# A change to a kernel

A Trainium2 kernel in raw Bass. Each change is traced through the code before it is run; then its result is given, and at the end why.

## The inputs

From the reference program:

~~~python
D_MODEL = 1024
BATCH = 1
SEQ = 1024
DEPTH = 1
CTX_LEN = 256
GRID_W = 64
POOL_WIDTH = D_MODEL
POOL_GROUPS = 4
POOL_GROUP_DIM = POOL_WIDTH // POOL_GROUPS
POOL_WINDOWS = (2, 4, 8, 16)
N_HEADS = 16
QK_NOPE = 128
QK_ROPE = 64
V_DIM = 128
Q_LORA = 256
KV_LORA = 128
MLA_WIDTH = N_HEADS * V_DIM
ROPE_THETA = 10000.0
Q_BLOCK = 128
NORM_EPS = 1e-6
IN_SPLITS = (POOL_WIDTH, POOL_WIDTH, Q_LORA, KV_LORA + QK_ROPE, MLA_WIDTH, D_MODEL, D_MODEL)
IN_WIDTH = sum(IN_SPLITS)
kernel_name = "hybrid_pool_mla_prefix_dit_block"
_drawn_inputs = setup_inputs
def setup_inputs(seed: int = 0) -> dict:
    key = jax.random.key(seed)
    ks = jax.random.split(key, 20)
    f32 = jnp.float32
    n = lambda k, shape, s: jax.random.normal(k, shape, f32) * s
    return {
        "x": n(ks[0], (BATCH, SEQ, D_MODEL), 1.0),
        "c": n(ks[1], (BATCH, D_MODEL), 1.0),
        "ctx": n(ks[2], (BATCH, CTX_LEN, D_MODEL), 1.0),
        "c_ctx": n(ks[3], (D_MODEL,), 1.0),
        "ada_w": n(ks[4], (DEPTH, D_MODEL, 3 * D_MODEL), D_MODEL ** -0.5),
        "ada_b": n(ks[5], (DEPTH, 3 * D_MODEL), 0.02),
        "norm_g": 1.0 + n(ks[6], (DEPTH, D_MODEL), 0.05),
        "w_in": n(ks[7], (DEPTH, D_MODEL, IN_WIDTH), D_MODEL ** -0.5),
        "b_gate": n(ks[8], (DEPTH, 2 * D_MODEL), 0.02),
        "w_pool": n(ks[9], (DEPTH, POOL_GROUPS, POOL_GROUP_DIM, POOL_GROUP_DIM), POOL_GROUP_DIM ** -0.5),
        "pool_scale": 1.0 + n(ks[10], (DEPTH, POOL_WIDTH), 0.1),
        "q_norm_g": 1.0 + n(ks[11], (DEPTH, Q_LORA), 0.05),
        "w_qb": n(ks[12], (DEPTH, Q_LORA, N_HEADS * (QK_NOPE + QK_ROPE)), Q_LORA ** -0.5),
        "kv_norm_g": 1.0 + n(ks[13], (DEPTH, KV_LORA), 0.05),
        "w_kvb": n(ks[14], (DEPTH, KV_LORA, N_HEADS * (QK_NOPE + V_DIM)), KV_LORA ** -0.5),
        "w_proj_pool": n(ks[15], (DEPTH, POOL_WIDTH, D_MODEL), POOL_WIDTH ** -0.5),
        "w_proj_mla": n(ks[16], (DEPTH, MLA_WIDTH, D_MODEL), MLA_WIDTH ** -0.5),
        "w_out": n(ks[17], (DEPTH, D_MODEL, D_MODEL), D_MODEL ** -0.5),
        "final_g": 1.0 + n(ks[18], (D_MODEL,), 0.05),
    }
def setup_inputs(seed=0):
    import zlib
    import numpy as np
    out = dict(_drawn_inputs(seed))
    spreads = {}
    factors = {'ctx': 8.0,
     'ada_b': 4.093,
     'norm_g': 2.679,
     'b_gate': 8.0,
     'q_norm_g': 8.0,
     'kv_norm_g': 8.0}
    for name, (base, spread) in spreads.items():
        noise = np.random.default_rng([zlib.crc32(name.encode()), seed]).standard_normal(out[name].shape)
        drawn = base * np.exp(spread * noise) if base else spread * noise
        out[name] = __import__('jax').numpy.asarray(drawn.astype(out[name].dtype))
    for name, factor in factors.items():
        out[name] = (out[name] * factor).astype(out[name].dtype)
    return out
~~~

## The kernel

This version passes the check below. Parts that the changes do not touch are left out, as marked.

~~~python
from contextlib import ExitStack
import concourse.bass as bass
from concourse import mybir
F32 = mybir.dt.float32
F32R = mybir.dt.float32r
BF16 = mybir.dt.bfloat16
ACT = mybir.ActivationFunctionType
ALU = mybir.AluOpType
AX_X = mybir.AxisListType.X
P = 128
D = 1024
KT = D // P
SEQ = 1024
CTX = 256
XT = SEQ // P
CT = CTX // P
KEYS = SEQ + CTX
NKT = KEYS // P
HALF = 512
NHALF = SEQ // HALF
QT = HALF // P
# ... lines 22 to 24 left out
ROPE = 64
RH = ROPE // 2
VD = 128
QL = 256
QLT = QL // P
KVL = 128
LORA = QL + KVL + ROPE
MLA = HEADS * VD
WINDOWS = (2, 4, 8, 16)
GROUPS = len(WINDOWS)
PAD = max(WINDOWS) // 2
UW = SEQ + 2 * PAD
EPS = 1e-6
SCALE = float(NOPE + ROPE) ** -0.5
O_U = 0
O_GP = O_U + D
O_QA = O_GP + D
# ... lines 42 to 45 left out
R_ADAB, R_NG, R_BG, R_PS, R_QG, R_C, R_CC, R_END = 0, 24, 32, 48, 56, 58, 66, 74
# ... lines 47 to 52 left out
def loaded_as(nc, ctx, raw_name, name, shape):
    with nc.sbuf_tensor(raw_name, shape, F32) as raw:
        pass
    return raw, ctx.enter_context(nc.sbuf_tensor(name, shape, F32R))
# ... lines 57 to 81 stand in the diff
        rst = sb("rst", [P, XT + CT])
        rstd = sb("rstd", [P, XT + CT])
        lms = sb("lms", [P, XT + CT, 2])
        lsd = sb("lsd", [P, XT + CT, 2])
        lrs = sb("lrs", [P, XT + CT, 2])
# ... lines 87 to 93 left out
        def pb(name):
            return ctx.enter_context(nc.psum_tensor(name, [P, 512], F32))
        ps_ada = pb("ps_ada")
        ps_x = [pb("ps_x0"), pb("ps_x1")]
        ps_p = [pb("ps_p0"), pb("ps_p1")]
# ... lines 99 to 119 stand in the diff
        xn_rdy = sem("xn_rdy")
        x_ps = sem("x_ps")
        hH_rdy = sem("hH_rdy")
        ht_rdy = sem("ht_rdy")
        hL_rdy = sem("hL_rdy")
        wlH_rdy = sem("wlH_rdy")
        wlL_rdy = sem("wlL_rdy")
        p_ps = sem("p_ps")
# ... lines 128 to 137 left out
        block = ctx.enter_context(nc.Block())
        def x_tile(t):
            return k.x[t * P:(t + 1) * P, :] if t < XT else k.ctx[(t - XT) * P:(t - XT + 1) * P, :]
        def hslice(g, ft):
            t0, n = GT[g]
# ... lines 143 to 208 stand in the diff
                n = 2 * t if t < XT else 2 * XT + (t - XT)
                if t < XT:
                    act.wait_ge(lms_rdy, n) if n else None
                    nc.scalar.activation(junk[:, 0:QL], ps[:, 0:QL], ACT.Square, scale=QL ** -0.5,
                                         accum_out=lms[:, t, 0:1]).then_inc(lms_rdy, 1)
# ... lines 214 to 218 left out
                nc.scalar.activation(junk[:, 0:KVL], ps[:, c0:c0 + KVL], ACT.Square, scale=KVL ** -0.5,
                                     accum_out=lms[:, t, 1:2]).then_inc(lms_rdy, 1)
# ... lines 221 to 223 left out
            def latent_hi(t):
# ... lines 225 to 228 left out
                nc.scalar.activation(krH[:, t % 2, :, :], kr[:, t % 2, :].unsqueeze(1).to_broadcast([P, 2, ROPE]),
                                     ACT.Copy).then_inc(latH_rdy, 1)
            def latent_T_hi(t):
                act.wait_ge(t_ps, t + 1)
                c = slice(t * P, (t + 1) * P)
                if t < XT:
                    for i in range(QLT):
                        nc.scalar.activation(k.qnH[:, i, c], ps_t[:, i * P:(i + 1) * P], ACT.Copy,
# ... lines 237 to 251 stand in the diff
                    latent_T_hi(t - 1)
                latent_hi(t)
            latent_T_hi(XT + CT - 1)
        @block.vector
        def _(dve):
            nc.vector.memset(k.eps[:], EPS)
            dve.wait_ge(vt_ps, 1)
            nc.vector.tensor_copy(k.vt[:, 0:R_END], ps_v[:, 0:R_END]).then_inc(vt_rdy, 1)
            dve.wait_ge(th_rdy, 1)
            nc.vector.scalar_tensor_tensor(out=cond[:].rearrange("p a j -> p j a"),
# ... lines 262 to 267 stand in the diff
                t0, n = GT[g]
                dve.wait_ge(rst_rdy, g + 1)
# ... lines 270 to 276 stand in the diff
                    i = KT * g + ft
                    dve.wait_ge(x_ps, i + 1)
                    dve.wait_ge(hH_rdy, i + 1)
                    if i >= 2:
                        dve.wait_ge(hL_rdy, i - 1)
                    _, _, n = hslice(g, ft)
# ... lines 283 to 288 stand in the diff
                ps = ps_p[s]
                c0 = QL if t < XT else 0
                dve.wait_ge(lsd_rdy, t + 1)
# ... lines 292 to 295 left out
                if t < XT:
# ... lines 297 to 304 left out
                if t < XT:
# ... lines 306 to 313 left out
                    nc.vector.tensor_tensor(kr[:, s, RH:ROPE], rp1[:, s, RH:ROPE], rp2[:, s, RH:ROPE],
                                            ALU.add).then_inc(lat_rdy, 1)
# ... lines 316 to 318 left out
            def latents_lo(t):
# ... lines 320 to 322 left out
                nc.vector.tensor_tensor(krL[:, s, :, :], kr[:, s, :].unsqueeze(1).to_broadcast([P, 2, ROPE]),
                                        krH[:, s, :, :].bitcast(F32), ALU.subtract).then_inc(latL_rdy, 1)
            def latents_T_lo(t):
                c = slice(t * P, (t + 1) * P)
                dve.wait_ge(tH_rdy, t + 1)
                if t < XT:
                    for i in range(QLT):
                        nc.vector.scalar_tensor_tensor(out=k.qnL[:, i, c], in0=ps_t[:, i * P:(i + 1) * P],
                                                       scalar=k.qgs[:, i:i + 1], in1=k.qnH[:, i, c].bitcast(F32),
                                                       op0=ALU.mult, op1=ALU.subtract)
# ... lines 333 to 340 stand in the diff
            dve.wait_ge(mod_rdy, 1)
            nc.vector.scalar_tensor_tensor(out=gain[:], in0=mod[:, KT:2 * KT, :], scalar=1.0,
                                           in1=k.vt[:, R_NG:R_NG + KT].unsqueeze(2).to_broadcast([P, KT, 2]),
# ... lines 344 to 365 stand in the diff
                for ft in range(KT):
                    i = KT * g + ft
                    pool.wait_ge(ht_rdy, i + 1)
# ... lines 369 to 415 stand in the diff
                if t:
                    pe.wait_ge(tL_rdy, t)
                if t < XT:
                    for i in range(QLT):
                        nc.tensor.transpose(ps_t[:, i * P:(i + 1) * P], qn[:, s, i * P:(i + 1) * P], k.ident[:])
                nc.tensor.transpose(ps_t[:, 2 * P:3 * P], cn[:, s, :], k.ident[:])
                nc.tensor.transpose(ps_t[:, 3 * P:4 * P], krH[:, s, :, :].rearrange("p a b -> p (a b)").bitcast(F32),
# ... lines 423 to 452 stand in the diff
    GP0 = G0 + GROUPS * (G_PER + 1)
    MM0, MP0, PA0 = GP0 + KT, GP0 + 2 * KT, GP0 + 3 * KT
    UNITS = PA0 + KT
# ... lines 456 to 460 left out
    assert UNITS % 2 == 0 and GM % 4 == 0 and G_USES % 4 == 0
    with ExitStack() as ctx:
        def sb(name, shape, dt=F32):
# ... lines 464 to 470 stand in the diff
        dH = sb("dH", [P, 2, SEQ], F32R)
        dL = sb("dL", [P, 2, SEQ], F32R)
        pA = sb("pA", [P, UW])
        pB = sb("pB", [P, UW])
# ... lines 475 to 482 stand in the diff
        half_ps = sem("half_ps")
# ... lines 484 to 489 stand in the diff
        win = sem("win")
        d_rdy = sem("d_rdy")
        dH_rdy = sem("dH_rdy")
        dL_rdy = sem("dL_rdy")
# ... lines 494 to 497 left out
        block = ctx.enter_context(nc.Block())
        def w_cols(c0):
            return k.w_in[:, bass.ds(c0, P)].rearrange("(a p) n -> p a n", p=P)
        @block.sync
# ... lines 502 to 509 stand in the diff
                    load(b, w_cols((2 * i + b) * P + O_U))
            for g in range(GROUPS):
                if g:
                    sp.wait_ge(d_rdy, 2 * g)
                sp.dma_start(inv[:], k.pool_inv[g:g + 1, :].to_broadcast([P, SEQ])).then_inc(inv_in, 16)
                n = G0 + (G_PER + 1) * g
                with sp.Fori(0, G_PER // 2) as i:
                    for b in range(2):
                        sp.wait_ge(wL_rdy, 2 * i + (n + b - 1))
                        load((n + b) % 2, w_cols((2 * i + (G_PER * g + b)) * P + O_GM))
                n += G_PER
# ... lines 521 to 531 stand in the diff
                for h in range(2):
                    sp.wait_ge(ev_dve, 4 * i + (MMM + 2 * b + h - 1))
                    sp.dma_start(th[:, h, :], k.thp_d[bass.ds(2 * i + b, 1), :, h * HALF:(h + 1) * HALF]
                                 .rearrange("a p n -> p (a n)")).then_inc(thp_in[h], 16)
            for b in range(2):
                sp.wait_ge(wL_rdy, PA0 + b - 1)
# ... lines 538 to 540 left out
            with sp.Fori(0, KT // 2 - 1) as i:
                for b in range(2):
                    pool_tanh(i, b)
                    sp.wait_ge(wL_rdy, 2 * i + (PA0 + b + 1))
# ... lines 545 to 548 left out
        def _(pool):
            def split(slot, n):
# ... lines 551 to 568 stand in the diff
                        m = GM + G_USES * g + 2 * q + h
                        act.wait_ge((half_ps, used)[h], (KT + (G_PER + 3) * g, G0 + (G_PER + 1) * g)[h] + q + 1)
                        if g or q:
                            act.wait_ge(ev_dve, m - 1 if q else m - 5)
                        nc.scalar.activation(th[:, h, :], bank[m % 4][:], ACT.Tanh, scale=0.5).then_inc(th_rdy, 1)
# ... lines 574 to 583 left out
            with act.Fori(0, KT // 2) as i:
                for b in range(2):
                    for h in range(2):
                        act.wait_ge((half_ps, used)[h], 2 * i + ((GPH, GP0)[h] + b + 1))
                        act.wait_ge(ev_dve, 4 * i + (GPM + 2 * b + h - 1))
                        nc.scalar.activation(th[:, h, :], bank[2 * b + h][:], ACT.Tanh, scale=0.5).then_inc(th_rdy, 1)
            act.wait_ge(zp_rdy, 2 * KT)
            for seg, (dst, bg) in enumerate(((k.th_d, KT), (k.thp_d, 0))):
                for j in range(KT):
                    for h in range(2):
                        r = seg * 2 * KT + 2 * j + h
                        act.wait_ge((half_ps, used)[h], (GPH, GP0)[h] + (seg + 1) * KT + j + 1)
# ... lines 596 to 601 left out
            for kt in range(KT):
                nc.scalar.activation(k.hH[:, kt, :], up[:, kt, PAD:PAD + SEQ], ACT.Copy).then_inc(zpH_rdy, 1)
# ... lines 604 to 608 left out
                                      .rearrange("a p n -> p (a n)"), ob[:, h, :]).then_inc(stored[h], 16)
            for h in range(2):
# ... lines 611 to 616 stand in the diff
                    for h in range(2):
                        dve.wait_ge((half_ps, used)[h], 2 * i + (b + 1))
# ... lines 619 to 621 left out
            def pool_tile(g, j):
# ... lines 623 to 626 left out
                for lvl in range(g + 1):
# ... lines 628 to 633 left out
                    nc.vector.tensor_tensor(dst[:, lo:hi], src[:, lo - shift:hi - shift],
                                            src[:, lo + right:hi + right], ALU.add).then_inc(win, 1)
# ... lines 636 to 639 left out
                nc.vector.tensor_tensor(oth[:, 0:SEQ], cur[:, PAD:PAD + SEQ], inv[:], ALU.mult).then_inc(win, 1)
# ... lines 641 to 646 left out
            for g in range(GROUPS):
                for q in range(G_PER):
                    for h in range(2):
                        m = GM + G_USES * g + 2 * q + h
                        gi = G_PER * g + q
                        dve.wait_ge(th_rdy, 2 * gi + h + 1)
# ... lines 653 to 657 left out
                    if q in (1, 2):
                        j = 2 * g + q - 1
                        dve.wait_ge(dH_rdy, j + 1)
                        nc.vector.tensor_tensor(dL[:, q - 1, :], (pA if g % 2 else pB)[:, 0:SEQ],
                                                dH[:, q - 1, :].bitcast(F32), ALU.subtract).then_inc(dL_rdy, 1)
                        dve.wait_ge(dL_rdy, j + 1)
# ... lines 664 to 667 left out
                for dt in range(2):
                    for h in range(2):
# ... lines 670 to 672 left out
                        nc.vector.tensor_scalar(up[:, 2 * g + dt, PAD + h * HALF:PAD + (h + 1) * HALF], bank[m % 4][:],
                                                k.vt[:, R_PS + 2 * g + dt:R_PS + 2 * g + dt + 1], None,
                                                ALU.mult).then_inc(ev_dve, 1)
            for h in range(2):
                dve.wait_ge(stored[h], 16 * HEADS)
            with dve.Fori(0, KT // 2) as i:
                for b in range(2):
                    for h in range(2):
                        a = 2 * b + h
                        dve.wait_ge(th_rdy, 4 * i + (2 * HEADS + a + 1))
                        nc.vector.scalar_tensor_tensor(out=ob[:, h, :], in0=th[:, h, :], scalar=1.0,
                                                       in1=bank[a][:], op0=ALU.add, op1=ALU.mult).then_inc(ev_dve, 1)
                        dve.wait_ge(ev_dve, 4 * i + (GPM + a + 1))
                        t = up[:, bass.ds(2 * i + b, 1), PAD + h * HALF:PAD + (h + 1) * HALF]
# ... lines 687 to 695 stand in the diff
                        a = 2 * b + h
                        dve.wait_ge((half_ps, used)[h], 2 * i + ((GPH, GP0)[h] + 3 * KT + b + 1))
                        dve.wait_ge(thp_in[h], 32 * i + 16 * (b + 1))
                        dve.wait_ge(stored[h], 32 * i + 16 * (HEADS + 2 * KT + b))
                        nc.vector.scalar_tensor_tensor(out=ob[:, h, :], in0=th[:, h, :], scalar=1.0,
                                                       in1=bank[a][:], op0=ALU.add, op1=ALU.mult).then_inc(ev_dve, 1)
        @block.tensor
        def _(pe):
            def unit(slot, n, b0, free=None, free_at=0):
                pe.wait_ge(wL_rdy, n + 1)
# ... lines 706 to 721 left out
            for g in range(GROUPS):
# ... lines 723 to 727 left out
                pe.wait_ge(wL_rdy, n + 1)
                pe.wait_ge(dL_rdy, 2 * g + 2)
                for dt in range(2):
                    for h in range(2):
                        pe.wait_ge(ev_dve, m + 2 * dt + h - 3)
                        for kt in range(2):
                            w = slice(kt * 2 * P + dt * P, kt * 2 * P + (dt + 1) * P)
                            c = slice(h * HALF, (h + 1) * HALF)
                            last = mm3(nc, bank[2 * dt + h][:], wH[:, n % 2, w], wL[:, n % 2, w], dH[:, kt, c],
                                       dL[:, kt, c], kt == 0, kt == 1)
                        last.then_inc(used if dt and h else half_ps, 1)
            units(GP0, ev_dve, GPM - 3)
            pe.wait_ge(ev_dve, MMM)
            for b in range(2):
                unit(b, MM0 + b, 2 * b)
# ... lines 743 to 748 stand in the diff
                for h in range(2):
                    w, c = slice(kt * P, (kt + 1) * P), slice(h * HALF, (h + 1) * HALF)
                    last = mm3(nc, bank[h][:], wH[:, 0, w], wL[:, 0, w], k.hH[:, kt, c], k.hL[:, kt, c],
# ... lines 752 to 766 left out
    last = kind == "last"
# ... lines 768 to 794 left out
def stage_attention(nc, k):
# ... lines 796 to 798 left out
    with ExitStack() as ctx:
        def sb(name, shape, dt=F32):
            return ctx.enter_context(nc.sbuf_tensor(name, shape, dt))
        def sem(name):
            return ctx.enter_context(nc.semaphore(name))
# ... lines 804 to 945 left out
        def _(pool):
# ... lines 947 to 960 left out
            def rotate(r, at):
                pool.wait_ge(cs_in, 32 * r + 32)
                pool.wait_ge(sw_rdy, r + 1)
                nc.gpsimd.tensor_tensor(sw[:], sw[:], cs[:, 1, :], ALU.mult).then_inc(sn_rdy, 1)
                pool.wait_ge(m_free, at)
                pool.wait_ge(sn_rdy, r + 1)
                nc.gpsimd.tensor_tensor(t1[:], t1[:], sw[:], ALU.add).then_inc(tq_rdy, 1)
# ... lines 968 to 999 left out
        def _(act):
# ... lines 1001 to 1034 left out
            def exponent(u, j, qt):
# ... lines 1036 to 1038 left out
                nc.scalar.activation(E[:, j % 2, qt, :], ps_s[:, 0:KEYS], ACT.Exp, bias=nm[:, j % 2, qt:qt + 1],
                                     accum_out=sums[:, j % 2, qt:qt + 1]).then_inc(e_rdy, 1)
# ... lines 1041 to 1119 left out
        def _(dve):
            def lo(out, x, hi):
                return nc.vector.tensor_tensor(out, x, hi.bitcast(F32), ALU.subtract)
            def small(name, at, b, half=0, slot=0, hi=None, unit=None):
# ... lines 1124 to 1132 left out
                elif name == "R":
                    dve.wait_ge(m_ps, at + 1)
                    dve.wait_ge(sg_in, 16 * (unit + 1))
                    nc.vector.tensor_tensor(sg[:], sg[:], ps[:], ALU.mult).then_inc(m_free, 1)
                elif name == "o":
                    dve.wait_ge(m_ps, at + 1)
                    dve.wait_ge(m_free, at)
                    nc.vector.scalar_tensor_tensor(out=sg[:], in0=ps[:], scalar=0.5, in1=sg[:], op0=ALU.mult,
                                                   op1=ALU.mult).then_inc(m_free, 1)
                else:
# ... lines 1143 to 1145 left out
                    nc.vector.tensor_tensor(t, t, ps[:], ALU.add).then_inc(m_free, 1)
# ... lines 1147 to 1402 left out
def stage_output(nc, k):
    with ExitStack() as ctx:
        def sb(name, shape, dt=F32):
            return ctx.enter_context(nc.sbuf_tensor(name, shape, dt))
        def sem(name):
            return ctx.enter_context(nc.semaphore(name))
# ... lines 1409 to 1412 left out
        junk = sb("junk4", [P, D], BF16)
# ... lines 1414 to 1442 left out
        def _(sp):
# ... lines 1444 to 1450 left out
            sp.dma_start(fg[:], k.final_g.to_broadcast([P, D])).then_inc(fg_in, 16)
# ... lines 1452 to 1458 left out
            sp.wait_ge(res_rdy, XT)
            sp.dma_start(k.out[(XT - 1) * P:XT * P, :], res[:, (XT - 1) % 2, :]).then_inc(out_done[(XT - 1) % 2], 16)
            for b in range(2):
                sp.wait_ge(out_done[b], 16 * XT // 2)
# ... lines 1463 to 1469 left out
        def _(act):
            for kt in range(KT):
                act.wait_ge(wo_in[kt % 2], 16 * (kt // 2 + 1))
                nc.scalar.activation(woH[:, kt, :], wo_raw[:, kt, :], ACT.Copy).then_inc(woH_rdy, 1)
                act.wait_ge(y_rdy, kt + 1)
                nc.scalar.activation(yH[:, kt, :], k.yacc[:, kt, :], ACT.Copy).then_inc(yH_rdy, 1)
            for t in range(XT):
# ... lines 1477 to 1479 left out
                nc.scalar.activation(junk[:], res[:, t % 2, :], ACT.Square, accum_out=fsq[:, t, 0:1]).then_inc(sq_rdy, 1)
# ... lines 1481 to 1484 left out
        def _(dve):
            for kt in range(KT):
                t = k.yacc[:, kt, :]
                dve.wait_ge(br_in[kt % 2], 32 * (kt // 2 + 1))
                nc.vector.scalar_tensor_tensor(out=t, in0=th_in[:, kt, :], scalar=1.0, in1=t, op0=ALU.add,
                                               op1=ALU.mult).then_inc(br_step, 1)
                dve.wait_ge(br_step, kt + 1)
                nc.vector.tensor_tensor(t, t, yp_in[:, kt, :], ALU.add).then_inc(y_rdy, 1)
                dve.wait_ge(yH_rdy, kt + 1)
                nc.vector.tensor_tensor(yL[:, kt, :], t, yH[:, kt, :].bitcast(F32), ALU.subtract).then_inc(yL_rdy, 1)
# ... lines 1495 to 1499 left out
            for t in range(XT):
# ... lines 1501 to 1517 left out
                nc.vector.scalar_tensor_tensor(out=res[:, t % 2, :], in0=res[:, t % 2, :], scalar=fsq[:, t, 2:3],
                                               in1=fg[:], op0=ALU.mult, op1=ALU.mult).then_inc(res_rdy, 1)
        @block.tensor
        def _(pe):
            for h in range(2):
                for f in range(QT):
                    ft = h * QT + f
# ... lines 1525 to 1546 left out
def build_program(nc, k):
    with ExitStack() as ctx:
        def sb(name, shape, dt=F32):
            return ctx.enter_context(nc.sbuf_tensor(name, shape, dt))
        k.ident = sb("ident", [P, P])
        k.vt = sb("vt", [P, R_END])
        k.eps = sb("eps", [P, 1])
# ... lines 1554 to 1559 stand in the diff
            k.qnH = lat("qnH", [P, QLT, SEQ])
            k.qnL = lat("qnL", [P, QLT, SEQ])
# ... lines 1562 to 1564 left out
            k.k2L = lat("k2L", [P, KEYS])
            k.ctokH = lat("ctokH", [P, NKT, KVL])
# ... lines 1567 to 1573 stand in the diff
            stage_attention(nc, k)
        stage_output(nc, k)
def rope_tables():
    import numpy as np
    half = ROPE // 2
    inv = (1.0 / (np.float32(10000.0) ** (np.arange(0, half, 2, dtype=np.float32) / np.float32(half)))).astype(np.float32)
    t = np.arange(SEQ)
    ang = np.concatenate([(t // 64).astype(np.float32)[:, None] * inv, (t % 64).astype(np.float32)[:, None] * inv], axis=1)
# ... lines 1582 to 1623 left out
~~~

## The check

Each version is built for the chip and then run in the instruction-level simulator with its race detector on. The run must end, and the outputs must be finite and agree with the reference within bounds. A version can fail by a data race, a semaphore race, a deadlock, NaN or inf, wrong values, a read of memory that it has not written, or a refusal by the build. The simulator fills memory that was never written with NaN and refuses most reads of bytes that still belong to an earlier tile.

## Change 1, to the kernel above

~~~diff
--- before.py
+++ after.py
@@ -57,25 +57,29 @@
 def stage_tokens(nc, k):
     GT = [(0, QT), (QT, QT), (XT, CT)]
     NG = len(GT)
+    XS = 6
+    AS = 4
+    assert XT + CT - XS == GT[0][1]
     with ExitStack() as ctx:
         def sb(name, shape, dt=F32):
             return ctx.enter_context(nc.sbuf_tensor(name, shape, dt))
         def sem(name):
             return ctx.enter_context(nc.semaphore(name))
         vecs = sb("vecs", [R_END, P])
-        xs = sb("xs", [P, QT, D])
+        xs = sb("xs", [P, XS, D])
         junk = sb("junk", [P, D], BF16)
-        ada = sb("ada", [P, 2, 2 * D])
         wlH = sb("wlH", [P, KT, LORA], F32R)
-        wlL = sb("wlL", [P, KT, LORA], F32R)
-        hcH = sb("hcH", [P, KT, CTX], F32R)
+        wl_raw, wlL = loaded_as(nc, ctx, "wl_raw", "wlL", [P, KT, LORA])
+        vec4, hcH = loaded_as(nc, ctx, "vec4", "hcH", [P, KT, CTX])
         hcL = sb("hcL", [P, KT, CTX], F32R)
         htmp = sb("htmp", [P, 2, HALF])
         kcos = sb("kcos", [P, XT, RH])
         ksin = sb("ksin", [P, XT, RH])
         kvg = sb("kvg", [P, KVL])
         condT = sb("condT", [P, 2 * KT])
-        cond = sb("cond", [P, KT, 2])
+        cond = k.cond
+        cond4 = sb("cond4", [P, KT, 4], F32R)
+        sel = sb("sel", [4, 2])
         mod = sb("mod", [P, 2 * KT, 2])
         gain = sb("gain", [P, KT, 2])
         ssq = sb("ssq", [P, XT + CT])
@@ -99,21 +103,26 @@
         ps_t = pb("ps_t")
         ps_u = pb("ps_u")
         ps_v = pb("ps_v")
+        ps_row = [ps_p[0], ps_p[1], ps_t, ps_u]
         vec_in = sem("vec_in")
         tab_in = sem("tab_in")
-        ada_in = [sem("ada_in0"), sem("ada_in1")]
-        gate_in = [sem("gate_in0"), sem("gate_in1")]
-        x_in = [sem(f"x_in{j}") for j in range(QT)]
+        ada_in = [sem(f"ada_in{j}") for j in range(AS)]
+        x_in = [sem(f"x_in{j}") for j in range(XS)]
         wl_in = sem("wl_in")
         vt_ps = sem("vt_ps")
         vt_rdy = sem("vt_rdy")
         th_rdy = sem("th_rdy")
         cond_rdy = sem("cond_rdy")
         ada_used = sem("ada_used")
-        gate_used = sem("gate_used")
+        cond4H_rdy = sem("cond4H_rdy")
+        cond4_rdy = sem("cond4_rdy")
+        adaH_rdy = sem("adaH_rdy")
+        adaL_rdy = sem("adaL_rdy")
+        row_act = sem("row_act")
+        row_dve = sem("row_dve")
+        ada_ps = sem("ada_ps")
         mod_rdy = sem("mod_rdy")
         gain_rdy = sem("gain_rdy")
-        gate_rdy = sem("gate_rdy")
         ssq_rdy = sem("ssq_rdy")
         rst_rdy = sem("rst_rdy")
         rstd_rdy = sem("rstd_rdy")
@@ -143,66 +152,77 @@
             if t0 < XT:
                 return k.hH[:, ft, t0 * P:(t0 + n) * P], k.hL[:, ft, t0 * P:(t0 + n) * P], n * P
             return hcH[:, ft, :], hcL[:, ft, :], n * P
+        def ada_slot(t, kt):
+            s = kt % AS
+            return t[:, 2 * s:2 * s + 2, :].rearrange("p a b -> p (a b)")
         @block.sync
         def _(sp):
             rows = [(k.c, R_C), (k.c_ctx, R_CC), (k.ada_b, R_ADAB), (k.norm_g, R_NG), (k.b_gate, R_BG),
                     (k.pool_scale, R_PS), (k.q_norm_g, R_QG)]
+            def ada_rows(kt):
+                if kt >= AS:
+                    sp.wait_ge(ada_used, kt - AS + 1)
+                sp.dma_start(ada_slot(k.h_raw, kt), k.ada_w[kt * P:(kt + 1) * P, 0:2 * D]).then_inc(ada_in[kt % AS], 16)
+            def tokens(t):
+                sp.dma_start(xs[:, t % XS, :], x_tile(t)).then_inc(x_in[t % XS], 16)
+            ada_rows(0)
             sp.dma_start(k.ident[:], k.ident_d).then_inc(vec_in, 16)
             for v, r in rows:
                 sp.dma_start(vecs[r:r + v.shape[0], :], v).then_inc(vec_in, 16)
-            for kt in range(KT):
-                if kt >= 2:
-                    sp.wait_ge(ada_used, kt - 1)
-                sp.dma_start(ada[:, kt % 2, :], k.ada_w[kt * P:(kt + 1) * P, 0:2 * D]).then_inc(ada_in[kt % 2], 16)
-                if kt < QT:
-                    sp.dma_start(xs[:, kt, :], x_tile(kt)).then_inc(x_in[kt], 16)
+            ada_rows(1)
+            for t in (0, 1):
+                tokens(t)
+            ada_rows(2)
+            for t in (2, 3):
+                tokens(t)
+            for kt in range(3, KT):
+                ada_rows(kt)
+            sp.dma_start(wl_raw[:], k.w_in[:, O_QA:O_QA + LORA].rearrange("(a p) n -> p a n", p=P)).then_inc(wl_in, 16)
+            for t in range(QT, XS):
+                tokens(t)
             sp.dma_start(kcos[:], k.kcos_d.rearrange("(t p) d -> p t d", p=P)).then_inc(tab_in, 16)
             sp.dma_start(ksin[:], k.ksin_d.rearrange("(t p) d -> p t d", p=P)).then_inc(tab_in, 16)
             sp.dma_start(kvg[:], k.kv_norm_g.to_broadcast([P, KVL])).then_inc(tab_in, 16)
-            sp.wait_ge(ada_used, KT)
-            sp.dma_start(ada[:].rearrange("p a b -> p (a b)")[:, 0:KT * LORA].rearrange("p (a b) -> p a b", a=KT),
-                         k.w_in[:, O_QA:O_QA + LORA].rearrange("(a p) n -> p a n", p=P)).then_inc(wl_in, 16)
-            for g in range(1, NG):
-                sp.wait_ge(x_ps, KT * g)
-                for j in range(GT[g][1]):
-                    sp.dma_start(xs[:, j, :], x_tile(GT[g][0] + j)).then_inc(x_in[j], 16)
-            sp.wait_ge(wlL_rdy, KT)
-            for kp in range(KT // 2):
-                if kp >= 2:
-                    sp.wait_ge(gate_used, kp - 1)
-                sp.dma_start(ada[:, kp % 2, :].rearrange("p (a b) -> p a b", a=2),
-                             k.ada_w[2 * kp * P:2 * (kp + 1) * P, 2 * D:3 * D].rearrange("(a p) n -> p a n", p=P)
-                             ).then_inc(gate_in[kp % 2], 16)
+            sp.wait_ge(x_ps, KT)
+            for t in range(XS, XT + CT):
+                tokens(t)
+            for n in range(2):
+                sp.dma_start(k.wst[:, n, :].rearrange("p (a n) -> p a n", a=KT),
+                             k.w_in[:, O_U + n * P:O_U + (n + 1) * P].rearrange("(a p) n -> p a n", p=P)
+                             ).then_inc(k.w_in_sem[n], 16)
         @block.scalar
         def _(act):
-            act.wait_ge(vt_rdy, 1)
-            nc.scalar.activation(condT[:], k.vt[:, R_C:R_END], ACT.Tanh, scale=0.5).then_inc(th_rdy, 1)
-            def token_stats(g):
+            def ada_hi(kt):
+                act.wait_ge(ada_in[kt % AS], 16 * (kt // AS + 1))
+                nc.scalar.activation(ada_slot(k.hH, kt), ada_slot(k.h_raw, kt), ACT.Copy).then_inc(adaH_rdy, 1)
+            def square(t):
+                act.wait_ge(x_in[t % XS], 16 * (t // XS + 1))
+                if t:
+                    act.wait_ge(ssq_rdy, t)
+                nc.scalar.activation(junk[:], xs[:, t % XS, :], ACT.Square, accum_out=ssq[:, t:t + 1]
+                                     ).then_inc(ssq_rdy, 1)
+            def root(g):
                 t0, n = GT[g]
-                for j in range(n):
-                    act.wait_ge(x_in[j], 16 * (g + 1))
-                    if t0 + j > 0:
-                        act.wait_ge(ssq_rdy, t0 + j)
-                    nc.scalar.activation(junk[:], xs[:, j, :], ACT.Square,
-                                         accum_out=ssq[:, t0 + j:t0 + j + 1]).then_inc(ssq_rdy, 1)
                 act.wait_ge(ssq_rdy, t0 + n)
                 nc.scalar.activation(rst[:, t0:t0 + n], ssq[:, t0:t0 + n], ACT.Sqrt, scale=1.0 / D,
                                      bias=k.eps[:, 0:1]).then_inc(rst_rdy, 1)
+            def token_stats(g):
+                t0, n = GT[g]
+                for t in range(t0, t0 + n):
+                    square(t)
+                root(g)
             def modulate(g):
                 if g == 0:
                     act.wait_ge(gain_rdy, 1)
+                    act.wait_ge(wl_in, 16)
                 for ft in range(KT):
                     act.wait_ge(x_ps, KT * g + ft + 1)
                     hi, _, n = hslice(g, ft)
                     j = int(g == NG - 1)
                     nc.scalar.activation(hi, ps_x[ft % 2][:, 0:n], ACT.Identity, scale=gain[:, ft, j:j + 1],
                                          bias=mod[:, ft, j:j + 1]).then_inc(hH_rdy, 1)
-            def w_lora():
-                act.wait_ge(wl_in, 16)
-                st = ada[:].rearrange("p a b -> p (a b)")
-                for kt in range(KT):
-                    nc.scalar.activation(wlH[:, kt, :], st[:, kt * LORA:(kt + 1) * LORA], ACT.Copy
-                                         ).then_inc(wlH_rdy, 1)
+                    if g == 0:
+                        nc.scalar.activation(wlH[:, ft, :], wl_raw[:, ft, :], ACT.Copy).then_inc(wlH_rdy, 1)
             def latent_stats(t):
                 act.wait_ge(p_ps, t + 1)
                 ps = ps_p[t % 2]
@@ -237,15 +257,32 @@
                                              scale=k.qgs[:, i:i + 1])
                 nc.scalar.activation(k.k2H[:, c], ps_t[:, 3 * P:4 * P], ACT.Copy)
                 nc.scalar.activation(k.cH[:, c], ps_t[:, 2 * P:3 * P], ACT.Copy).then_inc(tH_rdy, 1)
-            token_stats(0)
+            ada_hi(0)
+            act.wait_ge(vt_rdy, 1)
+            nc.scalar.activation(condT[:], k.vt[:, R_C:R_END], ACT.Tanh, scale=0.5).then_inc(th_rdy, 1)
+            act.wait_ge(cond_rdy, 1)
+            nc.scalar.activation(cond4[:, :, 0:2], cond[:], ACT.Copy).then_inc(cond4H_rdy, 1)
+            ada_hi(1)
+            for t in (0, 1):
+                square(t)
+            ada_hi(2)
+            for t in (2, 3):
+                square(t)
+            root(0)
+            for kt in range(3, KT):
+                ada_hi(kt)
+            act.wait_ge(ada_used, KT)
+            for c in range(2):
+                last = nc.scalar.activation(vec4[0:4, :, :].rearrange("p a b -> p (a b)")[:, c * HALF:(c + 1) * HALF],
+                                            ps_row[c][0:4, :], ACT.Copy)
+            last.then_inc(row_act, 1)
             modulate(0)
-            w_lora()
+            token_stats(1)
             for t in range(XT + CT):
                 if t == 2:
-                    token_stats(1)
                     modulate(1)
-                if t == 6:
                     token_stats(2)
+                if t == 5:
                     modulate(2)
                 latent_stats(t)
                 if t:
@@ -262,6 +299,10 @@
                                            in0=condT[:].rearrange("p (j a) -> p j a", j=2), scalar=1.0,
                                            in1=k.vt[:, R_C:R_END].rearrange("p (j a) -> p j a", j=2),
                                            op0=ALU.add, op1=ALU.mult).then_inc(cond_rdy, 1)
+            nc.vector.tensor_tensor(sel[:], k.ident[0:4, 0:2], k.ident[0:4, 2:4], ALU.add)
+            dve.wait_ge(cond4H_rdy, 1)
+            nc.vector.tensor_tensor(cond4[:, :, 2:4], cond[:], cond4[:, :, 0:2].bitcast(F32), ALU.subtract
+                                    ).then_inc(cond4_rdy, 1)
             nc.vector.tensor_scalar(k.qgs[:], k.vt[:, R_QG:R_QG + QLT], SCALE, None, ALU.mult)
             nc.vector.tensor_scalar(k.bgh[:], k.vt[:, R_BG:R_BG + 2 * KT], 0.5, None, ALU.mult)
             def normalise(g):
@@ -270,7 +311,7 @@
                 nc.vector.reciprocal(rstd[:, t0:t0 + n], rst[:, t0:t0 + n]).then_inc(rstd_rdy, 1)
                 dve.wait_ge(rstd_rdy, g + 1)
                 for j in range(n):
-                    nc.vector.tensor_scalar(xs[:, j, :], xs[:, j, :], rstd[:, t0 + j:t0 + j + 1], None,
+                    nc.vector.tensor_scalar(xs[:, (t0 + j) % XS, :], xs[:, (t0 + j) % XS, :], rstd[:, t0 + j:t0 + j + 1], None,
                                             ALU.mult).then_inc(xn_rdy, 1)
             def modulate(g):
                 for ft in range(KT):
@@ -283,6 +324,10 @@
                     j = int(g == NG - 1)
                     nc.vector.tensor_scalar(htmp[:, ft % 2, 0:n], ps_x[ft % 2][:, 0:n], gain[:, ft, j:j + 1],
                                             mod[:, ft, j:j + 1], ALU.mult, ALU.add).then_inc(ht_rdy, 1)
+                    if g == 0:
+                        dve.wait_ge(wlH_rdy, ft + 1)
+                        nc.vector.tensor_tensor(wlL[:, ft, :], wl_raw[:, ft, :], wlH[:, ft, :].bitcast(F32),
+                                                ALU.subtract).then_inc(wlL_rdy, 1)
             def latents(t):
                 s = t % 2
                 a = 0 if t < XT else 1
@@ -333,8 +378,18 @@
                 nc.vector.tensor_copy(k.k2L[:, c], ps_u[:, 0:P])
                 nc.vector.tensor_tensor(k.cL[:, c], ps_t[:, 2 * P:3 * P], k.cH[:, c].bitcast(F32),
                                         ALU.subtract).then_inc(tL_rdy, 1)
-            normalise(0)
+            for kt in range(KT):
+                if kt == 3:
+                    normalise(0)
+                dve.wait_ge(adaH_rdy, kt + 1)
+                nc.vector.tensor_tensor(ada_slot(k.hL, kt), ada_slot(k.h_raw, kt), ada_slot(k.hH, kt).bitcast(F32),
+                                        ALU.subtract).then_inc(adaL_rdy, 1)
             dve.wait_ge(ada_used, KT)
+            for c in range(2, 4):
+                last = nc.vector.tensor_copy(vec4[0:4, :, :].rearrange("p a b -> p (a b)")[:, c * HALF:(c + 1) * HALF],
+                                             ps_row[c][0:4, :])
+            last.then_inc(row_dve, 1)
+            dve.wait_ge(ada_ps, 1)
             b = k.vt[:, R_ADAB:R_ADAB + 2 * KT].unsqueeze(2).to_broadcast([P, 2 * KT, 2])
             nc.vector.scalar_tensor_tensor(out=mod[:], in0=ps_ada[:, 0:4 * KT].rearrange("p (a j) -> p a j", j=2),
                                            scalar=0.5, in1=b, op0=ALU.mult, op1=ALU.add).then_inc(mod_rdy, 1)
@@ -344,22 +399,18 @@
                                            op0=ALU.add, op1=ALU.mult).then_inc(gain_rdy, 1)
             dve.wait_ge(gain_rdy, 1)
             modulate(0)
+            normalise(1)
             for t in range(XT + CT):
                 if t == 2:
-                    normalise(1)
                     modulate(1)
-                if t == 6:
                     normalise(2)
+                if t == 5:
                     modulate(2)
                 latents(t)
                 if t:
                     latents_T_lo(t - 1)
                 latents_lo(t)
             latents_T_lo(XT + CT - 1)
-            dve.wait_ge(gate_used, KT // 2)
-            nc.vector.scalar_tensor_tensor(out=k.gateT[:], in0=ps_v[:, 0:KT],
-                                           scalar=0.5, in1=k.vt[:, R_ADAB + 2 * KT:R_ADAB + 3 * KT],
-                                           op0=ALU.mult, op1=ALU.add).then_inc(gate_rdy, 1)
         @block.gpsimd
         def _(pool):
             def modulated_lo(g):
@@ -369,47 +420,56 @@
                     hi, lo, n = hslice(g, ft)
                     nc.gpsimd.tensor_tensor(lo, htmp[:, ft % 2, 0:n], hi.bitcast(F32), ALU.subtract
                                             ).then_inc(hL_rdy, 1)
-            modulated_lo(0)
-            st = ada[:].rearrange("p a b -> p (a b)")
-            for kt in range(KT):
-                pool.wait_ge(wlH_rdy, kt + 1)
-                nc.gpsimd.tensor_tensor(wlL[:, kt, :], st[:, kt * LORA:(kt + 1) * LORA], wlH[:, kt, :].bitcast(F32),
-                                        ALU.subtract).then_inc(wlL_rdy, 1)
-            modulated_lo(1)
-            modulated_lo(2)
+            for g in range(NG):
+                modulated_lo(g)
         @block.tensor
         def _(pe):
             pe.wait_ge(vec_in, 16 * 8)
             nc.tensor.transpose(ps_v[:, 0:R_END], vecs[:], k.ident[0:R_END, 0:R_END]).then_inc(vt_ps, 1)
-            pe.wait_ge(cond_rdy, 1)
+            pe.wait_ge(cond4_rdy, 1)
             for kt in range(KT):
-                pe.wait_ge(ada_in[kt % 2], 16 * (kt // 2 + 1))
-                for o in range(2 * KT):
-                    last = nc.tensor.matmul(ps_ada[:, 2 * o:2 * o + 2], ada[:, kt % 2, o * P:(o + 1) * P],
-                                            cond[:, kt, :], start=(kt == 0 and o == 0), stop=(kt == KT - 1),
-                                            skip_group_check=True)
+                pe.wait_ge(adaL_rdy, kt + 1)
+                for c in range(4):
+                    cc = slice(c * HALF, (c + 1) * HALF)
+                    nc.tensor.matmul(ps_row[c][0:4, :], cond4[:, kt, :], ada_slot(k.hH, kt)[:, cc], start=(kt == 0),
+                                     stop=False)
+                    last = nc.tensor.matmul(ps_row[c][0:4, :], cond4[:, kt, :], ada_slot(k.hL, kt)[:, cc],
+                                            start=False, stop=(kt == KT - 1))
                 last.then_inc(ada_used, 1)
-            def transposes(g):
+            pe.wait_ge(row_act, 1)
+            pe.wait_ge(row_dve, 1)
+            for o in range(2 * KT):
+                last = nc.tensor.matmul(ps_ada[:, 2 * o:2 * o + 2],
+                                        vec4[0:4, :, :].rearrange("p a b -> p (a b)")[:, o * P:(o + 1) * P], sel[:],
+                                        start=True, stop=True)
+            last.then_inc(ada_ps, 1)
+            def transposes(g, ft):
                 t0, n = GT[g]
-                pe.wait_ge(xn_rdy, t0 + n)
-                for ft in range(KT):
-                    i = KT * g + ft
-                    if i >= 2:
-                        pe.wait_ge(ht_rdy, i - 1)
-                    for j in range(n):
-                        last = nc.tensor.transpose(ps_x[ft % 2][:, j * P:(j + 1) * P],
-                                                   xs[:, j, ft * P:(ft + 1) * P], k.ident[:])
-                    last.then_inc(x_ps, 1)
-            def project(t):
+                if ft == 0:
+                    pe.wait_ge(xn_rdy, t0 + n)
+                i = KT * g + ft
+                if i >= 2:
+                    pe.wait_ge(ht_rdy, i - 1)
+                for t in range(t0, t0 + n):
+                    last = nc.tensor.transpose(ps_x[ft % 2][:, (t - t0) * P:(t - t0 + 1) * P],
+                                               xs[:, t % XS, ft * P:(ft + 1) * P], k.ident[:])
+                last.then_inc(x_ps, 1)
+            def project(t, g=None):
                 w = LORA if t < XT else LORA - QL
                 hi, lo = (k.hH, k.hL) if t < XT else (hcH, hcL)
                 c = slice(t * P, (t + 1) * P) if t < XT else slice((t - XT) * P, (t - XT + 1) * P)
                 if t >= 2:
                     pe.wait_ge(lat_rdy, t - 1)
                 for kt in range(KT):
+                    if t == 0:
+                        pe.wait_ge(wlL_rdy, kt + 1)
+                        pe.wait_ge(hL_rdy, kt + 1)
                     last = mm3(nc, ps_p[t % 2][:, 0:w], hi[:, kt, c], lo[:, kt, c], wlH[:, kt, LORA - w:],
                                wlL[:, kt, LORA - w:], kt == 0, kt == KT - 1)
-                last.then_inc(p_ps, 1)
+                    if kt == KT - 1:
+                        last.then_inc(p_ps, 1)
+                    if g is not None:
+                        transposes(g, kt)
             def turn(t):
                 s = t % 2
                 pe.wait_ge(latL_rdy, t + 1)
@@ -423,30 +483,17 @@
                                     k.ident[:])
                 nc.tensor.transpose(ps_u[:, 0:P], krL[:, s, :, :].rearrange("p a b -> p (a b)").bitcast(F32),
                                     k.ident[:]).then_inc(t_ps, 1)
-            transposes(0)
-            pe.wait_ge(wlL_rdy, KT)
-            pe.wait_ge(hL_rdy, KT)
+            for ft in range(KT):
+                transposes(0, ft)
             for t in range(XT + CT):
-                if t == 2:
-                    transposes(1)
-                if t == 6:
-                    transposes(2)
                 if t == QT:
                     pe.wait_ge(hL_rdy, 2 * KT)
                 if t == XT:
                     pe.wait_ge(hL_rdy, 3 * KT)
-                project(t)
+                project(t, {2: 1, 5: 2}.get(t))
                 if t:
                     turn(t - 1)
             turn(XT + CT - 1)
-            for kp in range(KT // 2):
-                pe.wait_ge(gate_in[kp % 2], 16 * (kp // 2 + 1))
-                for a in range(2):
-                    for o in range(KT):
-                        last = nc.tensor.matmul(ps_v[:, o:o + 1], ada[:, kp % 2, a * D + o * P:a * D + (o + 1) * P],
-                                                cond[:, 2 * kp + a, 0:1], start=(kp == 0 and a == 0 and o == 0),
-                                                stop=(kp == KT // 2 - 1 and a == 1), skip_group_check=True)
-                last.then_inc(gate_used, 1)
 def stage_gates(nc, k):
     G_PER = HEADS // GROUPS
     G0 = KT
@@ -464,7 +511,7 @@
             return ctx.enter_context(nc.sbuf_tensor(name, shape, dt))
         def sem(name):
             return ctx.enter_context(nc.semaphore(name))
-        wst = sb("wst", [P, 2, D])
+        wst, w_in = k.wst, k.w_in_sem
         wH = sb("wH", [P, 2, D], F32R)
         wL = sb("wL", [P, 2, D], F32R)
         up = sb("up", [P, KT, UW])
@@ -475,8 +522,9 @@
         inv = sb("inv", [P, SEQ])
         th = sb("th", [P, 2, HALF])
         ob = sb("ob", [P, 2, HALF])
+        ones = sb("ones", [P, 1])
+        ps_gate = ctx.enter_context(nc.psum_tensor("ps_gate", [P, KT], F32))
         bank = [ctx.enter_context(nc.psum_tensor(f"ps_g{i}", [P, HALF], F32)) for i in range(4)]
-        w_in = [sem("w_in0"), sem("w_in1")]
         wH_rdy = sem("wH_rdy2")
         wL_rdy = sem("wL_rdy2")
         used = sem("w_used")
@@ -484,6 +532,11 @@
         ev_dve = sem("ev_dve")
         ev_act = sem("ev_act")
         pads = sem("pads")
+        ones_rdy = sem("ones_rdy")
+        gate_in = [sem("gate_in0"), sem("gate_in1")]
+        gate_sum = sem("gate_sum")
+        gate_ps = sem("gate_ps")
+        gate_rdy = sem("gate_rdy")
         th_rdy = sem("th_rdy2")
         stored = [sem("stored0"), sem("stored1")]
         inv_in = sem("inv_in")
@@ -502,8 +555,6 @@
         def _(sp):
             def load(slot, src):
                 sp.dma_start(wst[:, slot, :].rearrange("p (a n) -> p a n", a=KT), src).then_inc(w_in[slot], 16)
-            for n in range(2):
-                load(n, w_cols(O_U + n * P))
             with sp.Fori(1, KT // 2) as i:
                 for b in range(2):
                     sp.wait_ge(wL_rdy, 2 * i + (b - 1))
@@ -521,11 +572,19 @@
                 sp.wait_ge(wL_rdy, n - 1)
                 sp.dma_start(wst[:, n % 2, 0:2 * 2 * P].rearrange("p (a n) -> p a n", a=2),
                              k.w_pool[g].rearrange("(a p) n -> p a n", p=P)).then_inc(w_in[n % 2], 16)
+            sp.wait_ge(dL_rdy, KT)
+            for kt in range(2):
+                sp.dma_start((pA, pB)[kt][:, 0:D], k.ada_w[kt * P:(kt + 1) * P, 2 * D:3 * D]).then_inc(gate_in[kt], 16)
             for n0, off in ((GP0, O_GP), (MM0, O_MM), (MP0, O_MP)):
                 with sp.Fori(0, KT // 2) as i:
                     for b in range(2):
                         sp.wait_ge(wL_rdy, 2 * i + (n0 + b - 1))
                         load(b, w_cols((2 * i + b) * P + off))
+                if n0 == GP0:
+                    for kt in range(2, KT):
+                        sp.wait_ge(gate_sum, kt - 1)
+                        sp.dma_start((pA, pB)[kt % 2][:, 0:D], k.ada_w[kt * P:(kt + 1) * P, 2 * D:3 * D]
+                                     ).then_inc(gate_in[kt % 2], 16)
             def proj_weights(slot, j):
                 load(slot, k.w_proj_pool[:, bass.ds(j * P, P)].rearrange("(a p) n -> p a n", p=P))
             def pool_tanh(i, b):
@@ -551,18 +610,21 @@
                 pool.wait_ge(w_in[slot], (n - slot) * 8 + 16)
                 if n >= 2:
                     pool.wait_ge(used, n - 1)
+                if n == 1:
+                    pool.wait_ge(wL_rdy, 1)
                 nc.gpsimd.tensor_copy(wH[:, slot, :], wst[:, slot, :]).then_inc(wH_rdy, 1)
                 pool.wait_ge(wH_rdy, n + 1)
                 nc.gpsimd.tensor_tensor(wL[:, slot, :], wst[:, slot, :], wH[:, slot, :].bitcast(F32),
                                         ALU.subtract).then_inc(wL_rdy, 1)
-            for n in range(2):
-                split(n, n)
+            split(1, 1)
             nc.gpsimd.memset(up[:, :, 0:PAD], 0.0)
             nc.gpsimd.memset(up[:, :, PAD + SEQ:UW], 0.0).then_inc(pads, 1)
             for n in range(2, UNITS):
                 split(n % 2, n)
         @block.scalar
         def _(act):
+            act.wait_ge(w_in[0], 16)
+            nc.scalar.activation(wH[:, 0, :], wst[:, 0, :], ACT.Copy).then_inc(wH_rdy, 1)
             for g in range(GROUPS):
                 for q in range(G_PER):
                     for h in range(2):
@@ -611,6 +673,10 @@
                 act.wait_ge(stored[h], 16 * (HEADS + 3 * KT))
         @block.vector
         def _(dve):
+            dve.wait_ge(wH_rdy, 1)
+            nc.vector.tensor_tensor(wL[:, 0, :], wst[:, 0, :], wH[:, 0, :].bitcast(F32), ALU.subtract
+                                    ).then_inc(wL_rdy, 1)
+            nc.vector.memset(ones[:], 1.0).then_inc(ones_rdy, 1)
             dve.wait_ge(pads, 1)
             with dve.Fori(0, KT // 2) as i:
                 for b in range(2):
@@ -687,9 +753,22 @@
                         nc.vector.scalar_tensor_tensor(out=t, in0=t, scalar=0.5, in1=ob[:, h, :].unsqueeze(1),
                                                        op0=ALU.mult, op1=ALU.mult).then_inc(zp_rdy, 1)
             for kt in range(KT):
+                dve.wait_ge(gate_in[kt % 2], 16 * (kt // 2 + 1))
+                row, c = (pA, pB)[kt % 2][:, 0:D], k.cond[:, kt, 0:1]
+                if kt:
+                    dve.wait_ge(gate_sum, kt)
+                    nc.vector.scalar_tensor_tensor(out=inv[:], in0=row, scalar=c, in1=inv[:], op0=ALU.mult,
+                                                   op1=ALU.add).then_inc(gate_sum, 1)
+                else:
+                    nc.vector.tensor_scalar(inv[:], row, c, None, ALU.mult).then_inc(gate_sum, 1)
+            for kt in range(KT):
                 dve.wait_ge(zpH_rdy, kt + 1)
                 nc.vector.tensor_tensor(k.hL[:, kt, :], up[:, kt, PAD:PAD + SEQ], k.hH[:, kt, :].bitcast(F32),
                                         ALU.subtract).then_inc(zpL_rdy, 1)
+            dve.wait_ge(gate_ps, 1)
+            nc.vector.scalar_tensor_tensor(out=k.gateT[:], in0=ps_gate[:],
+                                           scalar=0.5, in1=k.vt[:, R_ADAB + 2 * KT:R_ADAB + 3 * KT],
+                                           op0=ALU.mult, op1=ALU.add).then_inc(gate_rdy, 1)
             with dve.Fori(0, KT // 2) as i:
                 for b in range(2):
                     for h in range(2):
@@ -743,6 +822,11 @@
             units(MM0, ev_act, -3, first=1)
             units(MP0, ev_act, 2 * KT - 3)
             pe.wait_ge(ev_act, 4 * KT)
+            pe.wait_ge(ones_rdy, 1)
+            pe.wait_ge(gate_sum, KT)
+            for o in range(KT):
+                last = nc.tensor.matmul(ps_gate[:, o:o + 1], inv[:, o * P:(o + 1) * P], ones[:], start=True, stop=True)
+            last.then_inc(gate_ps, 1)
             pe.wait_ge(wL_rdy, PA0 + 1)
             for kt in range(KT):
                 pe.wait_ge(zpL_rdy, kt + 1)
@@ -1554,6 +1638,7 @@
         k.qgs = sb("qgs", [P, QLT])
         k.bgh = sb("bgh", [P, 2 * KT])
         k.gateT = sb("gateT", [P, KT])
+        k.cond = sb("cond", [P, KT, 2])
         with ExitStack() as latents:
             def lat(name, shape, dt=F32R):
                 return latents.enter_context(nc.sbuf_tensor(name, shape, dt))
@@ -1567,7 +1652,9 @@
             k.ctokL = lat("ctokL", [P, NKT, KVL])
             with ExitStack() as early:
                 k.hH = early.enter_context(nc.sbuf_tensor("hH", [P, KT, SEQ], F32R))
-                k.hL = early.enter_context(nc.sbuf_tensor("hL", [P, KT, SEQ], F32R))
+                k.h_raw, k.hL = loaded_as(nc, early, "h_raw", "hL", [P, KT, SEQ])
+                k.wst = early.enter_context(nc.sbuf_tensor("wst", [P, 2, D], F32))
+                k.w_in_sem = [early.enter_context(nc.semaphore(f"w_in{b}")) for b in range(2)]
                 stage_tokens(nc, k)
                 stage_gates(nc, k)
             k.yacc = ctx.enter_context(nc.sbuf_tensor("yacc", [P, KT, SEQ], F32, side="right"))
~~~

### Trace

1. The hunks in order.
   - Token setup: `xs` grows to six slots and `ada` goes. `wl_raw`/`wlL`, `vec4`/`hcH` and `h_raw`/`hL` become aliased pairs. `cond4` and `sel` are new, and `cond` moves to `k`.
   - PSUM and semaphores: `ps_row` reuses `ps_p[0]`, `ps_p[1]`, `ps_t`, `ps_u`. New: four `ada_in`, six `x_in`, and `cond4H_rdy` to `ada_ps`.
   - SP: new load order, with the first two `k.wst` loads moved here.
   - ACT, DVE, Pool: split of `ada_w`, the row copy, `wlH`/`wlL` interleaved, groups 1 and 2 moved.
   - PE: row matmuls, 16 small matmuls, transposes inside `project`.
   - Gates: unit 0 split by ACT and DVE, and the gate computed through `pA`, `pB`, `inv`, `ones`, `ps_gate`.
   - Build: `k.cond`, `k.h_raw`, `k.wst`, `k.w_in_sem`.

2. Can an `ada_w` slot be overwritten early? Slot s is rows 2s and 2s+1 of `[P, 8, 1024]`, or 2048 columns.
   - Trip 0: SP fills `h_raw` slot 0, ACT waits `ada_in[0]`≥16 and writes `hH`, DVE waits `adaH_rdy`≥1 and subtracts in place into `hL`, PE waits `adaL_rdy`≥1.
   - Trip 4: SP waits `ada_used`≥1, put on the last matmul of trip 0. ACT waits `ada_in[0]`≥32 and so inherits that order for `hH`.
   - Trip 7: `ada_used`≥4, slot 3, `ada_in[3]`≥32.
   - The Trainium skill says matmuls complete in program order, so one increment covers all eight. Reuse is ordered.

3. Does the start-up sequence block?
   - SP needs no wait until `ada_rows(4)`; tokens 0 to 3 and vectors are issued by then.
   - PE needs `vec_in`≥128: identity plus seven rows, eight DMAs.
   - DVE gives `vt_rdy`, ACT the tanh, DVE `cond_rdy`, ACT `cond4H_rdy`, DVE `cond4_rdy`.
   - DVE meets `normalise(0)` at kt 3; ACT runs `root(0)` before `ada_hi(3)`, and neither needs trip 4.
   
   The chain advances.

4. Are the row values right? `cond4` holds two high parts and two low parts, and `ps_row[c][0:4, :]` accumulates over `hH` and `hL` with one start at kt 0. Each group has its own bank. `sel[p,j]` from the identity slices is 1 at p=j and p=j+2, so `vec4.T @ sel` adds high and low. Each product is `[128, 2]` at columns 2o, the layout that `mod` reads. Repeated `start=True` in `ps_ada` clears bits, not data, by the Trainium skill, and none of those groups accumulates. `sel` is written before `cond4_rdy` on DVE, and its identity input is covered by `vt_ps`. Values agree.

5. Does anything collide on `ps_row` or `vec4`? ACT reads banks 0 and 1, DVE banks 2 and 3, both after `ada_used`≥8. PE waits `row_act` and `row_dve` before touching them again. `hcH` overwrites `vec4` only in `modulate(2)`, behind `ada_ps`, `mod_rdy` and `gain_rdy`. Likewise `modulate(0)` overwrites `hH` after those waits. Ordered.

6. Token slots: tokens 0 to 5 use slots 0 to 5; 6 to 9 use 0 to 3 after `x_ps`≥8, when transposes of group 0 are done. `square(6)` waits `x_in[0]`≥32, `square(9)` waits `x_in[3]`≥32. `normalise(1)` waits `rst_rdy`≥2, whose squares need only that eighth transpose. Six slots suffice.

7. Could interleaving at t=2 deadlock? PE has done project 0, project 1 and turn 0; `project(2)` needs `lat_rdy`≥1. `transposes(1,0)` needs `xn_rdy`≥8, given before the DVE loop, and `ht_rdy`≥7. The next trips need `ht_rdy` 8, 9 and so on; ACT and DVE are both in `modulate(1)` at t=2, and Pool follows. `p_ps` rises before the last transpose, but ACT consumes it only later. At t=5 `xn_rdy`≥10 was produced at t=2. `project(4)` waits `hL_rdy`≥16, `project(8)` 24. No cycle.

8. `wlL` in place: ACT waits `wl_in`, copies tile ft, DVE waits `wlH_rdy`≥ft+1, and `project(0)` waits `wlL_rdy` and `hL_rdy` at kt+1 each trip. Later projections follow on PE. Closed.

9. Does the handover of unit 0 mix increments? ACT waits `w_in[0]`≥16 and raises `wH_rdy` to 1; DVE raises `wL_rdy` to 1; Pool for n=1 waits `wL_rdy`≥1 before raising `wH_rdy` to 2. Unit 2 reloads slot 0 at `wL_rdy`≥1, after both readers, and its split waits 2·8+16=32. The semaphores live in `early`, so the two earlier loads count.

10. Is `pA`/`pB` still in use when the gate loads land? SP waits `dL_rdy`≥8, the last subtraction of group 3, which itself waits `dH_rdy`. Some surrounding lines are left out; the printed consumers end there. kt 2 reloads `pA` at `gate_sum`≥1, kt 7 reloads `pB` at 6. DVE waits `gate_in` at 16, 16, 32, up to 64.

11. Does SP waiting on `gate_sum` before loading MM stall DVE? All eight GP units are already requested. DVE's GP loop needs only these, and gate accumulation follows with no PE dependency. SP then resumes. PE computes `ps_gate` before waiting `zpL_rdy`, and DVE waits `gate_ps` after giving `zpL_rdy`. `inv` is accumulated behind `gate_sum`, and `inv.T @ ones` sums partitions into the layout of `gateT`. Closed.

12. Space. Tokens: −16 KiB `ada`, +8 `xs`, +8 `wst`, and about 136 bytes. Gates, in bytes: `hH`/`hL` 65536; latents 47104, taking unprinted shapes from their use; `wst`/`wH`/`wL` 24576; `up` 33280; `dH`/`dL` 16384; `pA`/`pB` 8320; `inv`/`th`/`ob` 12288; persistent about 1000. That is about 208500 against about 212800, with only about 70 bytes new. PSUM holds `ps_gate` and four banks. How the allocator places a 32-byte `ps_gate` before full banks is not printed, and a straddle is the remaining doubt.

13. Weighing: no fault was reached. The riskiest new access is the reload of `h_raw` over `hL`, closed by `sp.wait_ge(ada_used, kt - AS + 1)`. The forecast is a pass, with bank placement of `ps_gate` and unprinted gate lines as residual risk.

Verdict before the run: it passes the check (chance of passing: 77 in 100).

### Result

The version passed the check.

## Why change 1 passed

A near version failed with a semaphore race:

~~~text
SemaphoreRace: DVE (I-2413) waits for semaphore $150 wH_rdy2 >= 1, which can be met by Pool (I-1674) (incremented it to 1) and also by Activation (I-1973) (incremented it to 2): on hardware the wait may pass after either.
~~~

From that version to this one:

~~~diff
--- before.py
+++ after.py
@@ -611,8 +611,8 @@
                 if n >= 2:
                     pool.wait_ge(used, n - 1)
+                if n == 1:
+                    pool.wait_ge(wL_rdy, 1)
                 nc.gpsimd.tensor_copy(wH[:, slot, :], wst[:, slot, :]).then_inc(wH_rdy, 1)
                 pool.wait_ge(wH_rdy, n + 1)
-                if n == 1:
-                    pool.wait_ge(wL_rdy, 1)
                 nc.gpsimd.tensor_tensor(wL[:, slot, :], wst[:, slot, :], wH[:, slot, :].bitcast(F32),
                                         ALU.subtract).then_inc(wL_rdy, 1)
~~~

The handover of unit 0 to ACT and DVE could most easily have broken. `wH_rdy` now has two incrementing engines: ACT after `wH[:, 0, :]`, and Pool after `wH[:, 1, :]` in `split(1, 1)`. DVE's `dve.wait_ge(wH_rdy, 1)` must mean ACT's copy.

The line that keeps it so is `pool.wait_ge(wL_rdy, 1)` under `if n == 1:`, before `nc.gpsimd.tensor_copy`. The first `wL_rdy` increment is DVE's subtraction, which follows `dve.wait_ge(wH_rdy, 1)`. So ACT raises `wH_rdy` to 1, DVE raises `wL_rdy` to 1, and only then can Pool raise `wH_rdy` to 2.

In the near version the same wait stands after Pool's copy and its `wH_rdy` increment. It orders only the `wL_rdy` increments. The message shows Pool (I-1674) raising `wH_rdy2` to 1 and Activation (I-1973) raising it to 2, so the wait of DVE (I-2413) can pass on Pool's increment. DVE could then subtract a `wH[:, 0, :]` that ACT has not written; that consequence is not run.

The deciding rule, that a wait must not be meetable by either of two unordered increments, comes from the message. The Trainium skill's architecture overview adds that engines run in parallel and synchronise only through semaphores.

On a chip. No chip run of this version is shown, and a pass in the simulator leaves that open.

The trace in hindsight. Step 9 decided the case: it asks whether the handover mixes increments and closes on Pool, which "waits `wL_rdy`≥1 before raising `wH_rdy` to 2", the order that the near version lacks. Step 13 ranks another access as riskiest, the reload of `h_raw`.

Recounted: the eight start-up DMAs give 128, unit 2 waits 2·8+16=32, and the gate-stage sum is about 208,490 of about 212,800 bytes. Step 10 rests partly on left-out lines. Step 12 takes latent shapes from their use and leaves the placement of the 32-byte `ps_gate` open; the pass settles that the build accepts it and the simulator reports no fault there.

To carry over. When a change moves one unit's work to other engines but keeps its counting semaphore, check, for each wait that counts one engine's increment but not the next engine's, that the next engine's increment is ordered after that wait or after the increments that it counted, and that the ordering wait stands before the instruction that increments.
